# A change to a kernel

A Trainium2 kernel in raw Bass. Each change is traced through the code before it is run; then its result is given, and at the end why.

## The inputs

From the reference program:

~~~python
D_MODEL = 1024
BATCH = 1
SEQ = 128
DEPTH = 2
DEC_BATCH = 1
DEC_SEQ = 256
PAST_LEN = 128
GRID_W = 64
N_EVEN = (DEPTH + 1) // 2
N_ODD = DEPTH // 2
CONV_DIM = 512
CONV_K = 3
POOL_WINDOWS = (2, 4, 8, 16)
N_POOL = 4
POOL_DIM = 512
POOL_GROUP = POOL_DIM // N_POOL
EVEN_IN = 3 * CONV_DIM + POOL_DIM
EVEN_MIX = CONV_DIM + POOL_DIM
N_HEADS = 8
QK_NOPE = 128
QK_ROPE = 64
QK_HEAD = QK_NOPE + QK_ROPE
V_DIM = 128
Q_RANK = 384
KV_RANK = 256
ROPE_THETA = 10000.0
Q_BLOCK = 128
FNET_GROUPS = 4
FNET_GROUP_DIM = 64
FNET_DIM = FNET_GROUPS * FNET_GROUP_DIM
ODD_IN = Q_RANK + KV_RANK + QK_ROPE + FNET_DIM
ODD_MIX = N_HEADS * V_DIM + FNET_DIM
D_FF = 2816
N_EXPERTS = 8
TOP_K = 2
D_FF_EXPERT = 1792
ALPHA = (2 * DEPTH) ** 0.25
BETA = (8 * DEPTH) ** -0.25
LN_EPS = 1e-5
RMS_EPS = 1e-6
kernel_name = "hybrid_diffusion_prefix_trunk_step"
~~~

The reference program's inputs, by name, type and shape:

~~~text
x_prompt: float32 [1, 128, 1024]
x_sample: float32 [1, 256, 1024]
cache_ckv: float32 [1, 1, 128, 256]
cache_kpe: float32 [1, 1, 128, 64]
c: float32 [1, 1024]
c_ctx: float32 [1024]
ada_w: float32 [2, 1024, 6144]
ada_b: float32 [2, 6144]
ln_g: float32 [2, 2, 1024]
ln_b: float32 [2, 2, 1024]
ev_w_in: float32 [1, 1024, 2048]
ev_conv_w: float32 [1, 3, 512]
ev_pool_w: float32 [1, 4, 128, 128]
ev_pool_scale: float32 [1, 512]
ev_w_out: float32 [1, 1024, 1024]
ffn_w_gate: float32 [1, 1024, 2816]
ffn_w_up: float32 [1, 1024, 2816]
ffn_w_down: float32 [1, 2816, 1024]
od_w_in: float32 [1, 1024, 960]
od_q_norm: float32 [1, 384]
od_kv_norm: float32 [1, 256]
od_w_q_b: float32 [1, 384, 1536]
od_w_kv_b: float32 [1, 256, 2048]
od_fnet_w: float32 [1, 256, 256]
od_w_out: float32 [1, 1280, 1024]
moe_router: float32 [1, 1024, 8]
moe_w_gate: float32 [1, 8, 1024, 1792]
moe_w_up: float32 [1, 8, 1024, 1792]
moe_w_down: float32 [1, 8, 1792, 1024]
~~~

## The kernel

This version passes the check below. Parts that the changes do not touch are left out, as marked.

~~~python
from contextlib import ExitStack
import numpy as np
import concourse.bass as bass
from concourse import mybir
F32 = mybir.dt.float32
F32R = mybir.dt.float32r
I32 = mybir.dt.int32
ALU = mybir.AluOpType
ACT = mybir.ActivationFunctionType
AX = mybir.AxisListType
P = 128
D = 1024
KD = D // P
SEQ, DEC, PAST = 128, 256, 128
TOK = SEQ + DEC
NG = TOK // P
# ... lines 17 to 28 left out
NE = 8
# ... lines 30 to 36 left out
NPANEL = 6 * D // PANEL
UCOL = 256
UNITS_FF = FF // UCOL
UNITS_E = FFE // UCOL
CODES = 3 * NE
# ... lines 42 to 44 left out
    at, out = 0, {}
# ... lines 46 to 49 left out
def base_constants():
    n = np.arange(P)
    row = lambda v: np.tile(np.asarray(v, np.float32)[None, :], (P, 1))
    cand = [(e, r) for e in range(NE) for r in (1, 2)]
    return columns([
# ... lines 55 to 58 left out
        ("expert", row(np.tile(np.arange(NE), NG))),
        ("item", row(np.arange(TABLE))),
        ("cand_code", row([e + NE * r for e, r in cand])),
        ("cand_expert", row([e for e, _ in cand])),
        ("base", row([j if j < NE else 0 for j in range(TABLE)])),
# ... lines 64 to 88 left out
def pool_counts():
    out = np.zeros((NPOOL, TOK), np.float32)
    for w, win in enumerate(WINDOWS):
        at = 0
# ... lines 93 to 103 left out
        n, at = self.n, self.n % RING
# ... lines 105 to 110 left out
class Ring:
    def __init__(self):
        self.landed, self.used, self.units = [0] * 4, [0] * 4, {}
    def unit(self, name, slot, dmas):
        before = self.used[slot]
        self.landed[slot] += 16 * dmas
        self.used[slot] += 1
# ... lines 118 to 125 left out
def plan():
    r = Ring()
    for p in range(NPANEL):
        r.unit(("ada", p), p % 4, 1)
# ... lines 130 to 133 left out
    for n, at in ((8, 2), (9, 3), (10, 1), (11, 2)):
        r.unit(("ada", n), at, 1)
    before_ff = list(r.used)
    for name, at in ((("ada", 12), 1), (("odin", 0), 2), (("odin", 1), 3), (("ada", 13), 0)):
        r.unit(name, at, 1)
    pair = (list(r.landed), list(r.used))
    for i in range(NH // 2):
        r.unit(("pair", i), 3, PAIR_DMAS)
    for name, at in ((("odout", 0), 1), (("odout", 1), 2), (("ada", 15), 3), (("ada", 14), 1)):
# ... lines 143 to 149 left out
def build(nc, x_prompt, x_sample, cache_ckv, cache_kpe, c, c_ctx, ada_w, ada_b, ln_g, ln_b, ev_w_in, ev_conv_w,
          ev_pool_w, ev_pool_scale, ev_w_out, ffn_w_gate, ffn_w_up, ffn_w_down, od_w_in, od_q_norm, od_kv_norm,
          od_w_q_b, od_w_kv_b, od_fnet_w, od_w_out, moe_router, moe_w_gate, moe_w_up, moe_w_down,
          base_rows, odd_rows, dft_rows, pool_inv, y_prompt, y_sample, new_ckv, new_kpe):
    ctx = ExitStack()
    with ctx:
        def sb(name, shape, dt=F32):
            return ctx.enter_context(nc.sbuf_tensor("sb_" + name, shape, dt))
        def sem(name):
            return ctx.enter_context(nc.semaphore(name))
        gate_rows = nc.dram_tensor("gate_rows", (DEPTH, 4, D), F32, kind="Internal").ap()
        WR = sb("ring", [P, 4, SLOT])
# ... lines 162 to 164 left out
        AS = nc.alloc_sbuf_tensor_at("sb_split_acts", [P, SLOT], F32R, offset=ring_at + 12 * SLOT)
        X = sb("x", [P, NG, D])
        HT = sb("ht", [P, KD, TOK])
        GB = sb("gate_rows", [P, 2, D])
        LG = sb("ln_gain", [P, D])
        LB = sb("ln_bias", [P, D])
        T = sb("temp", [P, D])
        CST = sb("constants", [P, BASE_ROWS.shape[1]])
        MT = sb("mod_cols", [P, DEPTH, 6 * KD, 2])
        ROWS = sb("rows", [NROWS, P])
        BROWS = sb("mod_bias_rows", [DEPTH * 6 * KD, P])
        COLS = sb("cols", [P, NROWS])
        BCOLS = sb("mod_bias", [P, DEPTH * 6 * KD])
# ... lines 178 to 183 stand in the diff
        scratch_at = nc.sbuf_base - 4 * SCRATCH
        PS = ctx.enter_context(nc.psum_tensor("ps", [P, 8, 512], F32))
        def cst(name, rows=P):
            at, n = BASE[name]
            return CST[0:rows, at:at + n]
        ident = cst("ident")
        def carve(*parts):
            at, out = 0, []
            for n in parts:
                out.append(SCR[:, at:at + n])
                at += n
            assert at <= SCRATCH, at
            return out
        ZW, UW = SEQ + DEC + 4, SEQ + DEC + 32
        UX, UB, Z, UP, ICNT, SA, SBB, CV, MIX, PW = carve(
            4 * TOK, 4 * TOK, 4 * ZW, 4 * UW, 4 * TOK, UW, UW, ZW, 8 * TOK, 4 * P)
# ... lines 200 to 205 left out
        SIL, HF = carve(TOK, TOK)
        HFS = nc.alloc_sbuf_tensor_at("sb_split_hidden", [P, 2, 2, TOK], F32R, offset=scratch_at + 4 * 1024)
        HX = AS[:, :].rearrange("p (s k n) -> p s k n", s=2, k=KD)
        (U, KDUP, CK, QHT, CKT, KPT, OC, FNW, GT, AT) = carve(
            NG * ODD_IN, 4 * P, KVR, 3 * TOK, 2 * 512, 512, ODD_ROWS.shape[1], 2 * FD, 2 * TOK, 4992)
        DC = AT[:, 2304:2304 + DFT_ROWS.shape[1]]
        KVN = AT[:, 3600:3600 + KVR]
        U, KDUP, QHT, CKT, FNW, GT = (r4(a, n) for a, n in ((U, NG), (KDUP, 4), (QHT, 3), (CKT, 2), (FNW, 2), (GT, 2)))
        FA = r4(AT[:, 0:2 * 768], 2)
        FT = r4(AT[:, 1536:1536 + 2 * TOK], 2)
        cut = np.cumsum([0, 2 * TOK, TOK, 256, 1024, 1024, 2 * TOK, 2 * TOK])
        QN, QP, RT, KT, VV, PB, PTB = (AT[:, int(a):int(b)] for a, b in zip(cut[:-1], cut[1:]))
# ... lines 218 to 225 stand in the diff
        YS = AS[:, 2 * D + 2 * UCOL:4 * D + 2 * UCOL].rearrange("p (s n) -> p s n", s=2)
        PT = AS[:, 4 * D + 2 * UCOL:4 * D + 2 * UCOL + TOK]
        landed = [sem(f"landed{s}") for s in range(4)]
        used = [sem(f"used{s}") for s in range(4)]
        names = """cst_in rows_in x_in stored lnp_in pw_in icnt_in oddc_in cache_in kvn_in
            fnw_in rout_in out_done kv_out rows_t cols_ready sc_ready mm_a mm_b st_a st_b cols_t cols_done mt_ready
            xt_t ht_a ht_d u_ps u_act u_dve z_pad mix_conv pp_ready pm_ps mix_pool y_ps var_ready sd_ready ln_x
            g_ps up_ps sil ff_h odi_ps odu ssq odn kd_ready odt_ps odt_a rot_ps kpt_ready f1_ps fa f2_ps ft
            f3_ps gt pj_ps pj_a pj_d qrot_ps qp_ready s_ps nmax e_done p_ready pt_ps pt_ready o_ps o_ready
            lg_ps hkt_ps hk d_ready ex_ready m_ready pos_ps tab_ready pos_ready
            gu_ps esil eh t_ps yd ysb y_lo x_last pg_ready ptt_ps pt_sb cb_ps cb_done mp_ready disp_ps xe_done
            gates_t gates_out x_full hi_done lo_done w_used hx_hi hx_lo fh_hi fh_lo xe_hi eht_hi eht_lo
            dve_chain act_chain pool_chain""".split()
        s = {n: sem(n) for n in names}
        (cst_in, rows_in, x_in, stored, lnp_in, pw_in, icnt_in, oddc_in, cache_in, kvn_in,
         fnw_in, rout_in, out_done, kv_out, rows_t, cols_ready, sc_ready, mm_a, mm_b, st_a, st_b, cols_t, cols_done, mt_ready,
         xt_t, ht_a, ht_d, u_ps, u_act, u_dve, z_pad, mix_conv, pp_ready, pm_ps, mix_pool, y_ps, var_ready, sd_ready,
         ln_x, g_ps, up_ps, sil, ff_h, odi_ps, odu, ssq, odn, kd_ready, odt_ps, odt_a, rot_ps, kpt_ready,
         f1_ps, fa, f2_ps, ft, f3_ps, gt, pj_ps, pj_a, pj_d, qrot_ps, qp_ready, s_ps, nmax, e_done, p_ready, pt_ps,
         pt_ready, o_ps, o_ready, lg_ps, hkt_ps, hk, d_ready, ex_ready, m_ready, pos_ps, tab_ready, pos_ready,
         gu_ps, esil, eh, t_ps, yd, ysb, y_lo, x_last, pg_ready, ptt_ps, pt_sb, cb_ps, cb_done, mp_ready, disp_ps,
         xe_done, gates_t, gates_out, x_full, hi_done, lo_done, w_used, hx_hi, hx_lo, fh_hi, fh_lo, xe_hi, eht_hi, eht_lo,
         dve_chain, act_chain, pool_chain) = (s[n] for n in names)
        raw_in = [sem(f"raw_in{r}") for r in range(RING)]
        ring, ring_before_ff, pair_base = plan()
# ... lines 251 to 270 left out
        MIXER_PANELS = -(-2 * D // PANEL)
        COMBOS = [(h, qt) for h in range(2) for qt in range(NG)]
        NC6 = len(COMBOS)
# ... lines 274 to 280 left out
        def more_items(eng):
            eng.wait_ge(tab_ready, 1)
            return eng.value_load(TAB[0:1, 0:1], min_val=NE - 1, max_val=TABLE - 4)
# ... lines 284 to 286 left out
        def _(sp):
            def free(name):
                sl, _, before = ring.units[name]
                if before:
                    sp.wait_ge(used[sl], before)
# ... lines 292 to 302 left out
            def gate_up_piece(piece, gate, up, more=0):
# ... lines 304 to 306 left out
                sp.dma_start(dst[:, :, 0:UCOL], gate).then_inc(raw_in[at], 16)
                sp.dma_start(dst[:, :, UCOL:2 * UCOL], up).then_inc(raw_in[at], 16)
# ... lines 309 to 316 left out
            def ff_gate_up(piece, u, c):
                cols = bass.ds(u * UCOL, UCOL)
                gate_up_piece(piece, fg[:, 2 * c:2 * c + 2, cols], fu[:, 2 * c:2 * c + 2, cols], more=int(c == 0))
            def ff_down(piece, u, b):
                down_piece(piece, fd[:, bass.ds(u, 1), b, :])
            def moe_gate_up(piece, e, u, c, more=0):
                one, rows, cols = bass.ds(e, 1), slice(2 * c * P, (2 * c + 2) * P), slice(u * UCOL, (u + 1) * UCOL)
                gate_up_piece(piece, moe_w_gate[0, one, rows, cols].rearrange("e (k p) n -> p (e k) n", p=P),
                              moe_w_up[0, one, rows, cols].rearrange("e (k p) n -> p (e k) n", p=P), more)
# ... lines 326 to 336 left out
            def ada(n):
                l, p = divmod(n, NPANEL)
                load(("ada", n), ada_w[l, :, p * PANEL:(p + 1) * PANEL])
            sp.dma_start(CST[:, :], base_rows).then_inc(cst_in, 16)
            sp.wait_ge(rows_in, 128)
            for n in range(NPANEL):
                ada(n)
# ... lines 344 to 350 left out
            for n in (8, 9):
                ada(n)
            sp.wait_ge(used[0], ring_before_ff[0])
            for c in range(4):
                ff_gate_up(FF_FIRST[c], 0, c)
            for n in (10, 11):
                ada(n)
# ... lines 358 to 366 left out
            ada(12)
            for t in range(2):
                load(("odin", t), od_w_in[0, :, t * 480:(t + 1) * 480])
            ada(13)
            qb = od_w_q_b[0].rearrange("(k p) (h c) -> p k h c", p=P, h=NH)
            kvb = od_w_kv_b[0].rearrange("(k p) (h c) -> p k h c", p=P, h=NH)
            with sp.Fori(0, NH // 2) as i:
                sp.wait_ge(used[3], i + pair_base[1][3])
# ... lines 375 to 387 left out
            sp.wait_ge(used[0], ring.used[0])
            for c in range(4):
                moe_gate_up(E_FIRST[c], 0, 0, c)
            ada(15)
            ada(14)
            moe_item(0, 0, 1)
            more = more_items(sp)
            with sp.Fori(0, more) as j:
                e = sp.value_load(TAB[0:1, bass.ds(j + 2 + TABLE, 1)], min_val=0, max_val=NE - 1)
                e_next = sp.value_load(TAB[0:1, bass.ds(j + 3 + TABLE, 1)], min_val=0, max_val=NE - 1)
# ... lines 398 to 403 left out
            sp.wait_ge(kv_out, 32)
        @block.gpsimd
        def _(pool):
# ... lines 407 to 421 left out
            def gain_bias(done):
                pool.wait_ge(lnp_in, 48 * (done + 1))
                for g in range(NG if done < 2 * DEPTH - 1 else 1):
                    pool.wait_ge(ln_x, NG * done + g + 1)
                    if done < 2 * DEPTH - 1:
                        pool.wait_ge(xt_t, 2 * NG * (done + 1) + 2 * g + 2)
                    ch(pool.tensor_tensor(X[:, g, :], X[:, g, :], LG[:, :], ALU.mult))
# ... lines 429 to 434 stand in the diff
            pool.wait_ge(icnt_in, 16)
            pool.wait_ge(z_pad, 2)
            for g, win in enumerate(WINDOWS):
                pool.wait_ge(u_act, g + 1)
                src, width, step, bufs = UP[:, g, :], UW, 1, (SA, SBB)
                while step < win:
                    width -= step
# ... lines 442 to 447 left out
                for tok, at, n in SEGU:
                    last = pool.tensor_tensor(PP[:, g, tok:tok + n], PP[:, g, tok:tok + n], UP[:, g, at:at + n], ALU.subtract)
# ... lines 450 to 465 left out
            for p in range(2 * NG):
                g, b = divmod(p, 2)
                if p == 0:
                    pool.wait_ge(odu, 2 * NG)
                last = pool.tensor_copy(KDUP[:, g if g == 0 else g + 1, b * ROPE:(b + 1) * ROPE],
                                        U[:, g, QR + KVR:QR + KVR + ROPE])
            last.then_inc(kd_ready, 1)
# ... lines 473 to 481 stand in the diff
            gain_bias(3)
        @block.scalar
        def _(act):
            act.dma_start(ROWS[19:27, :], c_ctx.rearrange("(t p) -> t p", p=P)).then_inc(rows_in, 16)
            act.dma_start(ROWS[27:35, :], latent_cond).then_inc(rows_in, 16)
            act.dma_start(ROWS[0:12, :], ev_conv_w[0].rearrange("k (t p) -> (k t) p", p=P)).then_inc(rows_in, 16)
# ... lines 488 to 501 left out
            def modulate(st):
                l, j = divmod(st, 2)
                act.wait_ge(mt_ready, st) if st else act.wait_ge(cols_done, MIXER_PANELS)
                for q in (0, 1, 2, 3, 5):
                    g, half = divmod(q, 2)
                    cond = min(g, 1)
                    act.wait_ge(xt_t, 2 * NG * st + q + 1)
                    for b in range(4):
                        k = half * 4 + b
                        last = nc.scalar.activation(HT[:, k, g * P:(g + 1) * P], PS[:, q, b * P:(b + 1) * P], ACT.Identity,
                                                    scale=MT[:, l, (3 * j + 1) * KD + k, cond:cond + 1],
                                                    bias=MT[:, l, 3 * j * KD + k, cond:cond + 1])
                    last.then_inc(ht_a, 1)
            modulate(0)
            for t in range(12):
                act.wait_ge(u_ps, t + 1)
                if t >= 4:
                    dst = (UX, UB)[t // 4 - 1]
                    nc.scalar.copy(dst[:, t % 4, :], PS[:, t % 4, 0:TOK]).then_inc(u_act, 1)
# ... lines 521 to 525 left out
            for g in range(NPOOL):
                act.wait_ge(pm_ps, g + 1)
                nc.scalar.activation(MIX[:, 4 + g, :], PS[:, 6 + g % 2, 0:TOK], ACT.Identity,
                                     scale=COLS[:, 12 + g:13 + g]).then_inc(mix_pool, 1)
            sqrt_ln(1)
            modulate(1)
# ... lines 532 to 536 left out
                nc.scalar.copy(WS[:, at, 0, :], RAW[:, at, :]).then_inc(hi_done, 1)
            def ff_hidden(f, b):
                act.wait_ge(g_ps, f + 1)
                nc.scalar.activation(SIL, PS[:, 6, 0:TOK], ACT.Silu).then_inc(sil, 1)
                act.wait_ge(ff_h, f + 1)
                nc.scalar.copy(HFS[:, b, 0, :], HF).then_inc(fh_hi, 1)
            act.wait_ge(ht_d, 2)
# ... lines 544 to 552 stand in the diff
            ff_hidden(1, 1)
            with act.Fori(0, FF_ITERS) as i:
                for b in range(2):
                    for c in range(RING):
                        high(ff_piece(i * 2 + b, c), ff_used(i * 2 + b, c))
                    ff_hidden(i * 4 + (2 + 2 * b), 0)
                    ff_hidden(i * 4 + (3 + 2 * b), 1)
            high(FF_LAST, FF_LAST_USED)
            sqrt_ln(4)
            modulate(2)
# ... lines 563 to 577 left out
            for q in range(6):
                act.wait_ge(odt_ps, q + 1)
                if q < 3:
                    ins = nc.scalar.activation(QHT[:, q, :], PS[:, q, 0:TOK], ACT.Identity, scale=COLS[:, 16 + q:17 + q])
# ... lines 582 to 585 left out
                ins.then_inc(odt_a, 1)
            act.wait_ge(o_ready, 1)
            with act.Fori(0, NH // 2) as i:
                for q in range(3):
                    act.wait_ge(pj_ps, i * 7 + q + 1)
                    nc.scalar.copy(QN[:, q, :] if q < 2 else QP, PS[:, q, 0:TOK]).then_inc(pj_a, 1)
                for cc in range(NC6 + 2):
# ... lines 593 to 598 stand in the diff
                    if cc >= 2:
                        b = cc - 2
                        n = P * (keys(COMBOS[b][1])[1] - keys(COMBOS[b][1])[0])
                        act.wait_ge(pt_ps, i * NC6 + b + 1)
# ... lines 603 to 608 stand in the diff
                nc.scalar.copy(HK[:, g, half * 512:(half + 1) * 512], PS[:, 1 + q, :]).then_inc(hk, 1)
            act.wait_ge(d_ready, 1)
            nc.scalar.activation(MS[:, 3:6], MS[:, 0:3], ACT.Exp).then_inc(ex_ready, 1)
            def dispatched(i):
                act.wait_ge(disp_ps, i + 1)
                nc.scalar.copy(XES[:, 0, :], PS[:, 4:6, :].rearrange("p a n -> p (a n)")).then_inc(xe_hi, 1)
            def y_out(i):
                act.wait_ge(yd, i)
                nc.scalar.copy(YS[:, 0, :], PS[:, 2:4, :].rearrange("p a n -> p (a n)")).then_inc(ysb, 1)
            def item(i, first):
                for u in range(UNITS_E):
                    v = i * UNITS_E + u
                    act.wait_ge(gu_ps, v + 1)
                    nc.scalar.activation(ESIL, PS[:, 0, 0:UCOL], ACT.Silu).then_inc(esil, 1)
# ... lines 623 to 629 left out
                    nc.scalar.copy(EHS[:, 0, :], PS[:, 1, 0:UCOL]).then_inc(eht_hi, 1)
# ... lines 631 to 633 left out
            for at in (1, 2):
                act.wait_ge(used[at], ring.used[at])
            for c in range(4):
                high(E_FIRST[c], None)
            act.wait_ge(used[3], ring.used[3])
# ... lines 639 to 645 left out
        def _(dve):
# ... lines 647 to 659 left out
            ch(last)
            def ada(group, between={}):
                def cols(n):
                    l, p = divmod(n, NPANEL)
                    k = PANEL // P
                    at = l * 6 * KD + p * k
                    dve.wait_ge(cols_t, n + 1)
# ... lines 667 to 678 stand in the diff
                        between[n]()
                cols(group[-1])
                for n in GATES_AT.get(group[-1], ()):
                    a = slice(2 * (n % 2), 2 * (n % 2) + 2)
                    dve.wait_ge(gates_t, GATES_AT[group[-1]][-1] + 1)
                    if n >= 2:
                        dve.wait_ge(stored, 16 * (n - 1))
                    V.tensor_copy(GS[:, a, :], PS[0:KD, 6, 256 * (n % 2):256 * (n % 2) + 256].rearrange("k (a p) -> k a p", a=2))\
                        .then_inc(gates_out, 1)
                for st in FOLDS_AT.get(group[-1], ()):
                    l, j = divmod(st, 2)
                    dve.wait_ge(cols_done, group[-1] + 1)
                    lg, lb = (COLS[:, at + (st - 1) * KD:at + st * KD].unsqueeze(2).broadcast_to([P, KD, 2]) for at in (35, 67))
                    shift, scale = (MT[:, l, (3 * j + i) * KD:(3 * j + i + 1) * KD, :] for i in range(2))
                    tmp = T[:, 0:2 * KD].rearrange("p (k c) -> p k c", c=2)
                    ch(V.tensor_tensor(tmp, scale, lb, ALU.mult))
                    ch(V.tensor_tensor(shift, shift, tmp, ALU.add))
                    V.tensor_tensor(scale, scale, lg, ALU.mult).then_inc(mt_ready, 1)
# ... lines 697 to 704 left out
            def layer_norm(st, n_sd, y_of):
# ... lines 706 to 717 left out
                def normalise(g):
# ... lines 719 to 721 left out
                    V.tensor_scalar(x, x, SM[:, 28 + 2 * g:29 + 2 * g], SM[:, 2 * g + 1:2 * g + 2], ALU.subtract, ALU.mult)\
# ... lines 723 to 737 left out
            def modulate(st):
                l, j = divmod(st, 2)
                dve.wait_ge(mt_ready, st) if st else dve.wait_ge(cols_done, MIXER_PANELS)
                dve.wait_ge(xt_t, 2 * NG * st + 5)
                for k in range(4):
                    last = V.tensor_scalar(HT[:, k, 2 * P:3 * P], PS[:, 4, k * P:(k + 1) * P],
                                           MT[:, l, (3 * j + 1) * KD + k, 1:2], MT[:, l, 3 * j * KD + k, 1:2],
                                           ALU.mult, ALU.add)
                last.then_inc(ht_d, 1)
            ada(range(NPANEL), {3: lambda: modulate(0)})
# ... lines 748 to 754 left out
            for ct in range(4):
                w = ZW - 2
                tap = lambda k: COLS[:, 4 * k + ct:4 * k + ct + 1]
                if ct:
                    dve.wait_ge(mix_conv, ct)
                ch(V.tensor_scalar(CV[:, 0:w], Z[:, ct, 0:w], tap(0), None, ALU.mult))
                ch(V.scalar_tensor_tensor(CV[:, 0:w], Z[:, ct, 1:1 + w], tap(1), CV[:, 0:w], ALU.mult, ALU.add))
                ch(V.scalar_tensor_tensor(CV[:, 0:w], Z[:, ct, 2:2 + w], tap(2), CV[:, 0:w], ALU.mult, ALU.add))
                for tok, at, n in SEGZ:
# ... lines 764 to 770 stand in the diff
                V.tensor_tensor(WS[:, at, 1, :], RAW[:, at, :], WS[:, at, 0, :].bitcast(F32), ALU.subtract)\
                    .then_inc(lo_done, 1)
            def ff_hidden(f, b):
                dve.wait_ge(sil, f + 1)
                dve.wait_ge(up_ps, f + 1)
                if not (isinstance(f, int) and f == 0):
                    dve.wait_ge(fh_lo, f)
# ... lines 778 to 786 stand in the diff
            ff_hidden(1, 1)
            with dve.Fori(0, FF_ITERS) as i:
                for b in range(2):
                    for c in range(RING):
                        low(ff_piece(i * 2 + b, c))
                    ff_hidden(i * 4 + (2 + 2 * b), 0)
                    ff_hidden(i * 4 + (3 + 2 * b), 1)
            low(FF_LAST)
            layer_norm(1, 4, y_psum(1))
            modulate(2)
            ada([12])
# ... lines 798 to 818 left out
            for g in range(NG):
                for b in range(FG):
                    j = g * FG + b
                    part = U[:, g, f0 + b * FGD:f0 + (b + 1) * FGD]
                    last = V.tensor_scalar(part, part, T[:, 100 + 6 * j:101 + 6 * j], SM[:, 88 + j:89 + j],
                                           ALU.subtract, ALU.mult)
            last.then_inc(odn, 1)
            ada([13])
# ... lines 827 to 839 left out
            for j in range(2):
                dve.wait_ge(f2_ps, j + 1)
                V.tensor_copy(FT[:, j, :], PS[:, 4 + j, 0:TOK]).then_inc(ft, 1)
            for j in range(2):
                dve.wait_ge(f3_ps, j + 1)
                V.tensor_copy(GT[:, j, :], PS[:, j, 0:TOK]).then_inc(gt if j == 0 else o_ready, 1)
            per = 2 + NC6 * 2
            base = ch.n
            with dve.Fori(0, NH // 2) as i:
                ch.n = i * per + base
                for q in range(3, 7):
                    dve.wait_ge(pj_ps, i * 7 + q + 1)
                    dst = KT[:, q - 3, :] if q < 5 else VV[:, 2 * (q - 5):2 * (q - 5) + 2, :].rearrange("p a n -> p (a n)")
                    V.tensor_copy(dst, PS[:, q, :]).then_inc(pj_d, 1)
# ... lines 854 to 860 stand in the diff
                        dve.wait_ge(s_ps, i * NC6 + cc + 1)
                        ch(V.reduce_max(mx, PS[:, cc % 2, 0:n], AX.X))
                        V.tensor_scalar(nm, mx, -SCALE, None, ALU.mult).then_inc(nmax, 1)
                    if 1 <= cc <= NC6:
                        b = cc - 1
                        n = P * (keys(COMBOS[b][1])[1] - keys(COMBOS[b][1])[0])
                        den = SM[:, 106 + b % 2:107 + b % 2]
                        dve.wait_ge(e_done, i * NC6 + b + 1)
# ... lines 869 to 876 stand in the diff
                                      PS[:, 4 + b % 2:5 + b % 2, 0:P]).then_inc(o_ready, 1)
            ch.n = base + per * (NH // 2)
            layer_norm(2, 8, y_psum(2))
            ada([14])
            modulate(3)
            b3 = lambda a: a.unsqueeze(2).broadcast_to([P, NG, NE])
            cut = iter(range(8, 900, 24))
            take = lambda: MS[:, next(cut) + 4:][:, 0:24].rearrange("p (g e) -> p g e", g=NG)
            L, EQ, VI, K1, K2, L2, G, G2, M, PMX = (take() for _ in range(10))
            small = MS[:, 270:300]
# ... lines 887 to 892 stand in the diff
                ch(V.tensor_tensor(EQ, src, b3(m), ALU.is_equal))
                ch(V.scalar_tensor_tensor(VI, EQ, -100.0, eidx, ALU.mult, ALU.add))
                ch(V.tensor_reduce(im, VI, AX.X, ALU.min))
                ch(V.tensor_tensor(k, VI, b3(im), ALU.is_equal))
            best(L, m1, K1)
            ch(V.scalar_tensor_tensor(L2, K1, -1e30, L, ALU.mult, ALU.add))
            best(L2, m2, K2)
            V.tensor_tensor(M, K1, K2, ALU.add).then_inc(m_ready, 1)
            V.tensor_tensor(MS[:, 0:3], m2, m1, ALU.subtract).then_inc(d_ready, 1)
            V.memset(YACC.rearrange("p a n -> p (a n)"), 0.0).then_inc(cb_done, 1)
            dve.wait_ge(ex_ready, 1)
            ch(V.tensor_scalar(w1, MS[:, 3:6], 1.0, None, ALU.add))
            ch(V.reciprocal(w1, w1))
            ch(V.tensor_tensor(w2, MS[:, 3:6], w1, ALU.mult))
# ... lines 907 to 909 left out
            ada([15])
# ... lines 911 to 913 left out
            posa = POSA.rearrange("p (r e g) -> p r e g", r=3, e=NE)
            ga = GA.rearrange("p (r e g) -> p r e g", r=3, e=NE)
# ... lines 916 to 919 left out
            row = lambda at, n: MS[0:1, at:at + n]
# ... lines 921 to 926 left out
            ch(V.scalar_tensor_tensor(IX, PF, float(NE), EX, ALU.add, ALU.mult))
# ... lines 928 to 930 left out
            ch(V.tensor_scalar(TF[:, 0:1], PF[:, 15:16], float(NE - 1), None, ALU.add))
# ... lines 932 to 941 left out
            def one_hot(dst, i, signal):
                code = dve.value_load(TAB[0:1, bass.ds(i + 1, 1)] if not isinstance(i, int) else TAB[0:1, i + 1:i + 2],
                                      min_val=0, max_val=CODES - 1)
                for g in range(NG):
                    at = bass.ds(code * NG + g, 1)
                    last = V.tensor_scalar(dst[:, g, :], cst("iota"), POSA[:, at], None, ALU.is_equal)
                last.then_inc(signal, 1)
                return code
            def turned(i):
                dve.wait_ge(ptt_ps, i)
                V.tensor_copy(PT[:, :], PS[:, 6, 0:TOK]).then_inc(pt_sb, 1)
                dve.wait_ge(ysb, i)
                V.tensor_tensor(YS[:, 1, :], PS[:, 2:4, :].rearrange("p a n -> p (a n)"), YS[:, 0, :].bitcast(F32),
                                ALU.subtract).then_inc(y_lo, 1)
            def combined(j, q, code):
                g, half = divmod(q, 2)
                y = YACC[:, g, half * 512:(half + 1) * 512]
                dve.wait_ge(cb_ps, j * 2 * NG + q + 1)
                V.scalar_tensor_tensor(y, PS[:, 6 + q % 2, :], GA[:, bass.ds(code * NG + g, 1)], y, ALU.mult, ALU.add)\
                    .then_inc(cb_done, 1)
            def dispatched(i):
                dve.wait_ge(xe_hi, i + 1)
                V.tensor_tensor(XES[:, 1, :], PS[:, 4:6, :].rearrange("p a n -> p (a n)"), XES[:, 0, :].bitcast(F32),
                                ALU.subtract).then_inc(xe_done, 1)
            def item(i, first, j=0):
                dve.wait_ge(disp_ps, i + 1)
                one_hot(PM, i + 1, mp_ready)
                code = None if first else one_hot(PG, j, pg_ready)
                for u in range(UNITS_E):
                    v = i * UNITS_E + u
                    dve.wait_ge(esil, v + 1)
                    V.tensor_tensor(EH, ESIL, PS[:, 0, UCOL:2 * UCOL], ALU.mult).then_inc(eh, 1)
# ... lines 974 to 980 left out
                    V.tensor_tensor(EHS[:, 1, :], PS[:, 1, 0:UCOL], EHS[:, 0, :].bitcast(F32), ALU.subtract)\
# ... lines 982 to 989 left out
            one_hot(PM, 0, mp_ready)
# ... lines 991 to 996 left out
            code = one_hot(PG, more, pg_ready)
# ... lines 998 to 1002 left out
            layer_norm(3, 11, lambda g: YACC[:, g, :])
        @block.tensor
        def _(pe):
            mm, tr = nc.tensor.matmul, nc.tensor.transpose
# ... lines 1007 to 1011 left out
            def ada(group, after=None, between={}):
                def turn(n):
                    pe.wait_ge(st_a, n + 1)
                    pe.wait_ge(st_b, n + 1)
                    for k in range(PANEL // P):
                        last = tr(PS[:, 7, 384 + 2 * k:386 + 2 * k], STG[:, n % 2, k * P:(k + 1) * P], ident[0:2, 0:2])
                        if k == 0:
                            release(last, ("ada", n))
                    last.then_inc(cols_t, 1)
                for n in group:
                    w = slot(("ada", n)).rearrange("p (k n) -> p k n", k=KD)
                    wait_unit(pe, ("ada", n))
                    if n:
                        pe.wait_ge(st_a, n)
                    for h in range(2):
                        if h and n > group[0]:
                            pe.wait_ge(cols_done, n)
                        for k in range(KD):
                            if (h, k) == (0, 4) and n > group[0]:
                                turn(n - 1)
                            last = mm(PS[0:2, 6 + h, 0:384], SC[:, k, :], w[:, k, h * 384:(h + 1) * 384],
                                      start=(k == 0), stop=(k == KD - 1))
                            if (n, h, k) == (group[0], 0, 0) and after:
                                release(last, after)
                        last.then_inc((mm_a, mm_b)[h], 1)
                    if n in between:
                        between[n]()
                turn(group[-1])
                pe.wait_ge(cols_done, group[-1] + 1)
                for n in GATES_AT.get(group[-1], ()):
                    l, j = divmod(n, 2)
                    for cond in range(2):
                        at = (2 * j + cond) * P
                        last = tr(PS[0:KD, 6, at:at + P], MT[:, l, (3 * j + 2) * KD:(3 * j + 3) * KD, cond], ident)
                    last.then_inc(gates_t, 1)
            def release(ins, name):
                ins.then_inc(used[ring.units[name][0]], 1)
            def x_turned(st, after=None):
                for q in range(2 * NG):
# ... lines 1051 to 1058 left out
                    last.then_inc(xt_t, 1)
# ... lines 1060 to 1063 left out
            ada(range(NPANEL), between={3: lambda: x_turned(0)})
            h_ready(0)
            for t in range(16):
# ... lines 1067 to 1071 left out
                for k in range(KD):
                    last = mm(PS[:, t % 4, 0:TOK], w[:, k, (t % 4) * P:(t % 4 + 1) * P], HT[:, k, :],
# ... lines 1074 to 1077 left out
                if t == 11:
                    pe.wait_ge(pw_in, 16)
                    for g in range(NPOOL):
# ... lines 1081 to 1083 left out
                        mm(PS[:, 6 + g % 2, 0:TOK], PW[:, g, :], PP[:, g, :], start=True, stop=True).then_inc(pm_ps, 1)
            def project_out(units, per, lhs, ready, after=None):
                n = len(units) * per
                for k in range(n):
                    w = slot(units[k // per])[:, 0:per * D].rearrange("p (k n) -> p k n", k=per)
# ... lines 1089 to 1091 left out
                    for g in range(NG):
                        for h in range(2):
                            last = mm(PS[:, 2 * g + h, :], lhs(k)[:, g * P:(g + 1) * P], w[:, k % per, h * 512:(h + 1) * 512],
# ... lines 1095 to 1108 left out
            ada(range(8, 12), ("evout", 1), {8: lambda: x_turned(1)})
            h_ready(1)
            def product(out, left, right, start, stop):
                (lh, ll), (rh, rl) = left, right
                first = mm(out, lh, rh, start=start, stop=False)
                mm(out, lh, rl, start=False, stop=False)
                return first, mm(out, ll, rh, start=False, stop=stop)
            def halves(buf, *at):
                return buf[(slice(None), 0) + at], buf[(slice(None), 1) + at]
            def gate_up_w(piece, k, cols):
                at = (k % 2) * 2 * UCOL
                return tuple(WS[:, piece[1], part, at + cols.start:at + cols.stop] for part in range(2))
            def down_w(piece, h):
                return tuple(WS[:, piece[1], part, h * 512:(h + 1) * 512] for part in range(2))
            def ff_gate_up(f, b, four):
                if not (isinstance(f, int) and f == 0):
                    pe.wait_ge(ff_h, f)
                for j, sig in enumerate((g_ps, up_ps)):
                    for k in range(KD):
                        if (b, j, k % 2) == (0, 0, 0):
                            pe.wait_ge(lo_done, four[k // 2][0] + 1)
                        if isinstance(f, int) and (f, j) == (0, 0):
                            pe.wait_ge(hx_lo, k + 1)
                        cols = slice(j * UCOL + b * P, j * UCOL + (b + 1) * P)
                        _, last = product(PS[:, 6 + j, 0:TOK], gate_up_w(four[k // 2], k, cols), halves(HX, k),
# ... lines 1134 to 1164 left out
            ada([12])
            h_ready(2)
            for q in range(2 * NG):
# ... lines 1168 to 1171 left out
                for k in range(KD):
                    last = mm(PS[:, q, 0:480], HT[:, k, g * P:(g + 1) * P], w[:, k, :], start=(k == 0), stop=(k == KD - 1))
# ... lines 1174 to 1194 left out
            ada([13], ("odin", 1), {13: latents_turned})
            pe.wait_ge(oddc_in, 32)
            pe.wait_ge(odt_a, 6)
            mm(PS[:, 6, 0:DEC], odc("rot"), KPT[:, 2 * P:4 * P], start=True, stop=True).then_inc(rot_ps, 1)
# ... lines 1199 to 1201 left out
            for j in range(2):
                cols = slice(f0 + j * P, f0 + (j + 1) * P)
                mm(PS[:, 2 * j, 0:256], U[:, 0, cols], dft("prompt"), start=True, stop=True).then_inc(f1_ps, 1)
                for k in range(2):
                    last = mm(PS[:, 2 * j + 1, :], U[:, 1 + k, cols], dl[:, k, :], start=(k == 0), stop=(k == 1))
                last.then_inc(f1_ps, 1)
            for j in range(2):
                pe.wait_ge(fa, 2 * j + 2)
                for lo, n, a in ((0, SEQ, 0), (SEQ, DEC, 256)):
                    mm(PS[:, 4 + j, lo:lo + n], odc("chan_cos"), FA[:, j, a:a + n], start=True, stop=False)
                    last = mm(PS[:, 4 + j, lo:lo + n], odc("chan_nsin"), FA[:, j, a + n:a + 2 * n], start=False, stop=True)
# ... lines 1213 to 1215 left out
            for j in range(2):
                for k in range(2):
                    last = mm(PS[:, j, 0:TOK], FNW[:, k, j * P:(j + 1) * P], FT[:, k, :], start=(k == 0), stop=(k == 1))
# ... lines 1219 to 1224 left out
            with pe.Fori(0, NH // 2) as i:
                pe.wait_ge(landed[3], i * 16 * PAIR_DMAS + (pair_base[0][3] + 16 * PAIR_DMAS))
                pe.wait_ge(o_ready, i * NC6 + 1)
                for h in range(2):
                    for k in range(3):
                        last = mm(PS[:, h, 0:TOK], wq[:, k, h, :], QHT[:, k, :], start=(k == 0), stop=(k == 2))
                    last.then_inc(pj_ps, 1)
                for k in range(3):
                    last = mm(PS[:, 2, 0:TOK], wp[:, k, :], QHT[:, k, :], start=(k == 0), stop=(k == 2))
                last.then_inc(pj_ps, 1)
                for h in range(2):
                    for k in range(2):
                        last = mm(PS[:, 3 + h, :], wk[:, k, h, :], CKT[:, k, :], start=(k == 0), stop=(k == 1))
                    last.then_inc(pj_ps, 1)
                for kg in range(4):
                    for k in range(2):
                        last = mm(PS[:, 5 + kg // 2, (kg % 2) * 256:(kg % 2 + 1) * 256], CKT[:, k, kg * P:(kg + 1) * P],
                                  wv[:, k, :], start=(k == 0), stop=(k == 1))
                    if kg % 2:
                        last.then_inc(pj_ps, 1)
                pe.wait_ge(pj_a, i * 3 + 3)
# ... lines 1246 to 1252 stand in the diff
                        if cc >= 2:
                            pe.wait_ge(e_done, i * NC6 + cc - 1)
                        first = mm(PS[:, cc % 2, 0:hi - lo], QN[:, h, qt * P:(qt + 1) * P], KT[:, h, lo:hi],
                                   start=True, stop=False)
                        if cc == 0:
# ... lines 1258 to 1272 stand in the diff
                        if b >= 2:
                            pe.wait_ge(o_ready, i * NC6 + b)
                        for j in range(hi - lo):
                            last = mm(PS[:, 4 + b % 2, 0:P], VV[:, lo + j, h * P:(h + 1) * P], PTB[:, b % 2, j * P:(j + 1) * P],
                                      start=(j == 0), stop=(j == hi - lo - 1))
                        last.then_inc(o_ps, 1)
            def attn_ready(k):
                if k == 0:
                    pe.wait_ge(o_ready, NC6 * NH // 2 + 1)
                    pe.wait_ge(gt, 1)
            project_out([("odout", 0), ("odout", 1)], 5, lambda k: HT[:, k, :] if k < 8 else GT[:, k - 8, :], attn_ready)
# ... lines 1284 to 1293 stand in the diff
                g, half = divmod(q, 2)
                for b in range(4):
                    last = tr(PS[:, 1 + q, b * P:(b + 1) * P], HT[:, half * 4 + b, g * P:(g + 1) * P], ident)
                last.then_inc(hkt_ps, 1)
            pe.wait_ge(hk, 2 * NG)
            ada([15])
            pe.wait_ge(m_ready, 1)
            mask = MS[:, 8 + 4 + 8 * 24:8 + 4 + 9 * 24].rearrange("p (g e) -> p g e", g=NG)
            for g in range(NG + 1):
                for b in range(min(g + 1, NG)):
                    m = cst("before") if b == g else cst("ones")
                    last = mm(PS[:, 0, g * NE:(g + 1) * NE], m, mask[:, b, :], start=(b == 0), stop=(b == min(g, NG - 1)))
# ... lines 1306 to 1309 left out
            def dispatch(i):
# ... lines 1311 to 1313 left out
                for k in range(KD):
                    for g in range(NG):
                        last = mm(PS[:, 4 + k // 4, (k % 4) * P:(k % 4 + 1) * P], HK[:, g, k * P:(k + 1) * P], PM[:, g, :],
                                  start=(g == 0), stop=(g == NG - 1))
                last.then_inc(disp_ps, 1)
            def gate_up(i, u):
                if not (isinstance(i, int) and i == 0 and u == 0):
                    pe.wait_ge(eh, i * UNITS_E + u)
                for k in range(KD):
# ... lines 1323 to 1328 left out
                    _, last = product(PS[:, 0, :], halves(XES, slice(k * P, (k + 1) * P)),
                                      gate_up_w(piece, k, slice(0, 2 * UCOL)), k == 0, k == KD - 1)
# ... lines 1331 to 1349 left out
            def turn_selection(i):
                pe.wait_ge(pg_ready, i)
                for g in range(NG):
                    last = tr(PS[:, 6, g * P:(g + 1) * P], PG[:, g, :], ident)
# ... lines 1354 to 1356 left out
            def combine(i, j, chunks):
# ... lines 1358 to 1360 left out
                for q in chunks:
# ... lines 1362 to 1364 left out
                    for part in range(2):
                        last = mm(PS[:, 6 + q % 2, :], PT[:, g * P:(g + 1) * P], YS[:, part, half * 512:(half + 1) * 512],
                                  start=(part == 0), stop=(part == 1))
                    last.then_inc(cb_ps, 1)
            def item(i, first, j=0):
                for u in range(UNITS_E):
# ... lines 1371 to 1384 left out
                    for b in range(2):
                        last = tr(PS[:, 1, b * P:(b + 1) * P], EH[:, b * P:(b + 1) * P], ident)
# ... lines 1387 to 1397 left out
_INS = ["x_prompt", "x_sample", "cache_ckv", "cache_kpe", "c", "c_ctx", "ada_w", "ada_b", "ln_g", "ln_b", "ev_w_in",
        "ev_conv_w", "ev_pool_w", "ev_pool_scale", "ev_w_out", "ffn_w_gate", "ffn_w_up", "ffn_w_down", "od_w_in",
        "od_q_norm", "od_kv_norm", "od_w_q_b", "od_w_kv_b", "od_fnet_w", "od_w_out", "moe_router", "moe_w_gate",
        "moe_w_up", "moe_w_down"]
_OUTS = [(1, SEQ, D), (1, DEC, D), (1, 1, SEQ, KVR), (1, 1, SEQ, ROPE)]
# ... lines 1403 to 1417 left out
~~~

## The check

Each version is built for the chip and then run in the instruction-level simulator with its race detector on. The run must end, and the outputs must be finite and agree with the reference within bounds. A version can fail by a data race, a semaphore race, a deadlock, NaN or inf, wrong values, a read of memory that it has not written, or a refusal by the build. The simulator fills memory that was never written with NaN and refuses most reads of bytes that still belong to an earlier tile.

## Change 1, to the kernel above

~~~diff
--- before.py
+++ after.py
@@ -178,6 +178,7 @@
         SC = sb("silu_cond", [P, KD, 2])
         STG = sb("mod_stage", [2, 2, PANEL])
         GS = sb("gate_stage", [KD, 4, P])
+        ROUT = sb("router", [P, KD, NE])
         SM = sb("small", [P, 160])
         TAB = sb("item_table", [1, 1 + 2 * TABLE], I32)
         SCR = sb("scratch", [P, SCRATCH])
@@ -218,8 +219,8 @@
         QN, KT, VV, PB, PTB = (r4(a, n) for a, n in ((QN, 2), (KT, 2), (VV, 4), (PB, 2), (PTB, 2)))
         odc = lambda name: OC[:, ODD[name][0]:ODD[name][0] + ODD[name][1]]
         dft = lambda name: DC[:, DFT[name][0]:DFT[name][0] + DFT[name][1]]
-        (HK, YACC, PM, PG, ESIL, EH, POSA, GA, ROUT, MS) = carve(
-            NG * D, NG * D, TOK, TOK, UCOL, UCOL, CODES * NG, CODES * NG, KD * NE, 900)
+        (HK, YACC, PM, PG, ESIL, EH, POSA, GA, MS) = carve(
+            NG * D, NG * D, TOK, TOK, UCOL, UCOL, CODES * NG, CODES * NG, 900)
         HK, YACC, PM, PG = (r4(a, n) for a, n in ((HK, NG), (YACC, NG), (PM, NG), (PG, NG)))
         XES = AS[:, 0:2 * D].rearrange("p (s n) -> p s n", s=2)
         EHS = AS[:, 2 * D:2 * D + 2 * UCOL].rearrange("p (s n) -> p s n", s=2)
@@ -429,6 +430,7 @@
                     pool.tensor_tensor(X[:, g, :], X[:, g, :], LB[:, :], ALU.add).then_inc(x_full, 1)
             pool.dma_start(PW, ev_pool_w[0].rearrange("g c d -> c g d")).then_inc(pw_in, 16)
             pool.dma_start(ICNT, pool_inv.partition_broadcast(P)).then_inc(icnt_in, 16)
+            pool.dma_start(ROUT[:, :, :], moe_router[0].rearrange("(k p) e -> p k e", p=P)).then_inc(rout_in, 16)
             store_gate(0)
             store_gate(1)
             ln_params(0, 0)
@@ -473,9 +475,6 @@
             pool.wait_ge(odn, 2)
             pool.dma_start(new_ckv[0, 0], U[:, 0, QR:QR + KVR]).then_inc(kv_out, 16)
             pool.dma_start(new_kpe[0, 0], U[:, 0, QR + KVR:QR + KVR + ROPE]).then_inc(kv_out, 16)
-            pool.wait_ge(xt_t, 4 * 2 * NG)
-            pool.dma_start(ROUT.rearrange("p (k e) -> p k e", k=KD),
-                           moe_router[0].rearrange("(k p) e -> p k e", p=P)).then_inc(rout_in, 16)
             gain_bias(2)
             store_gate(3)
             ln_params(1, 1)
@@ -544,9 +543,10 @@
             act.wait_ge(ht_a, 10)
             for k in range(KD):
                 if k == 0:
-                    for at in (1, 2, 3):
-                        act.wait_ge(used[at], ring_before_ff[at])
+                    act.wait_ge(used[3], ring_before_ff[3])
                 nc.scalar.copy(HX[:, 0, k, :], HT[:, k, :]).then_inc(hx_hi, 1)
+            for at in (1, 2):
+                act.wait_ge(used[at], ring_before_ff[at])
             for c in range(5):
                 high(FF_FIRST[c], None)
             ff_hidden(0, 0)
@@ -593,6 +593,8 @@
                     if cc < NC6:
                         n = P * (keys(COMBOS[cc][1])[1] - keys(COMBOS[cc][1])[0])
                         act.wait_ge(nmax, i * NC6 + cc + 1)
+                        if cc >= 2:
+                            act.wait_ge(pt_ps, i * NC6 + cc - 1)
                         nc.scalar.activation(PB[:, cc % 2, 0:n], PS[:, cc % 2, 0:n], ACT.Exp, scale=SCALE,
                                              bias=SM[:, 104 + cc % 2:105 + cc % 2],
                                              accum_out=SM[:, 106 + cc % 2:107 + cc % 2]).then_inc(e_done, 1)
@@ -603,6 +605,7 @@
                         nc.scalar.copy(PTB[:, b % 2, 0:n], PS[:, 2 + b % 2, 0:n]).then_inc(pt_ready, 1)
             sqrt_ln(8)
             modulate(3)
+            act.wait_ge(kv_out, 32)
             for q in range(2 * NG):
                 g, half = divmod(q, 2)
                 act.wait_ge(hkt_ps, q + 1)
@@ -667,12 +670,12 @@
                     V.tensor_tensor(MT[:, l, p * k:(p + 1) * k, :], PS[:, 7, 384:384 + 2 * k].rearrange("p (k c) -> p k c", c=2),
                                     BCOLS[:, at:at + k].unsqueeze(2).broadcast_to([P, k, 2]), ALU.add).then_inc(cols_done, 1)
                 for n in group:
+                    if n > group[0]:
+                        cols(n - 1)
                     dve.wait_ge(mm_a, n + 1)
                     if n >= 2:
                         dve.wait_ge(cols_t, n - 1)
                     V.tensor_copy(STG[:, n % 2, 0:384], PS[0:2, 6, 0:384]).then_inc(st_a, 1)
-                    if n > group[0]:
-                        cols(n - 1)
                     dve.wait_ge(mm_b, n + 1)
                     V.tensor_copy(STG[:, n % 2, 384:768], PS[0:2, 7, 0:384]).then_inc(st_b, 1)
                     if n in between:
@@ -764,7 +767,11 @@
                     last = V.tensor_tensor(MIX[:, ct, tok:tok + n], CV[:, at - 1:at - 1 + n], UB[:, ct, tok:tok + n], ALU.mult)
                 last.then_inc(mix_conv, 1)
             layer_norm(0, 1, y_psum(0))
-            ada(range(8, 12), {8: lambda: modulate(1)})
+            def split_h():
+                for k in range(KD):
+                    dve.wait_ge(hx_hi, k + 1)
+                    V.tensor_tensor(HX[:, 1, k, :], HT[:, k, :], HX[:, 0, k, :].bitcast(F32), ALU.subtract).then_inc(hx_lo, 1)
+            ada(range(8, 12), {8: lambda: modulate(1), 10: split_h})
             def low(piece):
                 n, at, _ = piece
                 dve.wait_ge(hi_done, n + 1)
@@ -778,9 +785,6 @@
                 V.tensor_tensor(HF, SIL, PS[:, 7, 0:TOK], ALU.mult).then_inc(ff_h, 1)
                 dve.wait_ge(fh_hi, f + 1)
                 V.tensor_tensor(HFS[:, b, 1, :], HF, HFS[:, b, 0, :].bitcast(F32), ALU.subtract).then_inc(fh_lo, 1)
-            for k in range(KD):
-                dve.wait_ge(hx_hi, k + 1)
-                V.tensor_tensor(HX[:, 1, k, :], HT[:, k, :], HX[:, 0, k, :].bitcast(F32), ALU.subtract).then_inc(hx_lo, 1)
             for c in range(5):
                 low(FF_FIRST[c])
             ff_hidden(0, 0)
@@ -854,7 +858,7 @@
                 dve.wait_ge(pj_a, i * 3 + 3)
                 dve.wait_ge(qrot_ps, i + 1)
                 rope(QP[:, P:3 * P], PS[:, 7, 0:DEC], qp_ready)
-                for cc in range(NC6 + 3):
+                for cc in range(NC6 + 4):
                     if cc < NC6:
                         n = P * (keys(COMBOS[cc][1])[1] - keys(COMBOS[cc][1])[0])
                         mx, nm = SM[:, 108 + cc % 2:109 + cc % 2], SM[:, 104 + cc % 2:105 + cc % 2]
@@ -869,8 +873,8 @@
                         ch(V.reciprocal(SM[:, 110 + b % 2:111 + b % 2], den))
                         V.tensor_scalar(PB[:, b % 2, 0:n], PB[:, b % 2, 0:n], SM[:, 110 + b % 2:111 + b % 2], None,
                                         ALU.mult).then_inc(p_ready, 1)
-                    if cc >= 3:
-                        b = cc - 3
+                    if cc >= 4:
+                        b = cc - 4
                         h, qt = COMBOS[b]
                         dve.wait_ge(o_ps, i * NC6 + b + 1)
                         V.tensor_copy(HT[:, bass.ds(i * 2 + h, 1), qt * P:(qt + 1) * P],
@@ -887,6 +891,7 @@
             m1, m2, im, w1, w2 = (small[:, 3 * j:3 * j + 3] for j in range(5))
             eidx = cst("expert").rearrange("p (g e) -> p g e", g=NG)
             dve.wait_ge(lg_ps, 1)
+            dve.wait_ge(kv_out, 32)
             ch(V.tensor_copy(L, PS[:, 0, 0:24].rearrange("p (g e) -> p g e", g=NG)))
             def best(src, m, k):
                 ch(V.tensor_reduce(m, src, AX.X, ALU.max))
@@ -1246,7 +1251,7 @@
                 mm(PS[:, 7, 0:DEC], odc("rot"), QP[:, P:3 * P], start=True, stop=True).then_inc(qrot_ps, 1)
                 pe.wait_ge(pj_d, i * 4 + 4)
                 pe.wait_ge(qp_ready, i + 1)
-                for cc in range(NC6 + 2):
+                for cc in range(NC6 + 3):
                     if cc < NC6:
                         h, qt = COMBOS[cc]
                         lo, hi = (P * v for v in keys(qt))
@@ -1258,15 +1263,15 @@
                             first.then_inc(used[3], 1)
                         mm(PS[:, cc % 2, 0:hi - lo], QP[h * ROPE:(h + 1) * ROPE, qt * P:(qt + 1) * P],
                            KPT[h * ROPE:(h + 1) * ROPE, lo:hi], start=False, stop=True).then_inc(s_ps, 1)
-                    if 1 <= cc <= NC6:
-                        b = cc - 1
+                    if 2 <= cc < NC6 + 2:
+                        b = cc - 2
                         lo, hi = keys(COMBOS[b][1])
                         pe.wait_ge(p_ready, i * NC6 + b + 1)
                         for j in range(hi - lo):
                             last = tr(PS[:, 2 + b % 2, j * P:(j + 1) * P], PB[:, b % 2, j * P:(j + 1) * P], ident)
                         last.then_inc(pt_ps, 1)
-                    if cc >= 2:
-                        b = cc - 2
+                    if cc >= 3:
+                        b = cc - 3
                         h, qt = COMBOS[b]
                         lo, hi = keys(qt)
                         pe.wait_ge(pt_ready, i * NC6 + b + 1)
@@ -1284,10 +1289,9 @@
             ada([14], ("odout", 1), {14: lambda: x_turned(3)})
             h_ready(3)
             pe.wait_ge(rout_in, 16)
-            rw = ROUT.rearrange("p (k e) -> p k e", k=KD)
             for g in range(NG):
                 for k in range(KD):
-                    last = mm(PS[:, 0, g * NE:(g + 1) * NE], HT[:, k, g * P:(g + 1) * P], rw[:, k, :],
+                    last = mm(PS[:, 0, g * NE:(g + 1) * NE], HT[:, k, g * P:(g + 1) * P], ROUT[:, k, :],
                               start=(k == 0), stop=(k == KD - 1))
             last.then_inc(lg_ps, 1)
             for q in range(2 * NG):
~~~

### Trace

**Step 1. The hunks in order.**
- New SBUF tensor `ROUT` [128, 8, 8], 256 bytes per partition. `ROUT` leaves the third `carve`, so `MS` moves down 64 elements.
- pool: the router DMA moves to the start. The later DMA and its `xt_t` 24 wait go.
- act, FFN entry: the HX copies wait only `used[3]`. `used[1]` and `used[2]` are waited for after them.
- act, attention: `pt_ps` is awaited before the exp for `cc >= 2`.
- act and dve: `kv_out` 32 is awaited before the MoE scratch writes.
- dve `ada`: `cols(n - 1)` precedes the `mm_a` wait. `split_h` runs inside `ada` at n = 10.
- Attention: PE transposes at b = cc-2 and multiplies by V at b = cc-3. dve evacuates at b = cc-4. Loop ends become NC6+3 and NC6+4.
- PE router matmul reads `ROUT[:, k, :]`.

**Step 2. Who fills ROUT before PE reads it?** The single writer is `pool.dma_start(ROUT[:, :, :], ...).then_inc(rout_in, 16)`, with shape [p, k, e] on both sides and dtype F32. PE keeps `pe.wait_ge(rout_in, 16)`, and one DMA gives the full 16. The tensor no longer overlaps scratch, so the early landing overwrites nothing. The operand is `[128, 8]` in SBUF, legal as a moving operand.

**Step 3. Does the allocation shift break fixed addresses?** `ROUT` is made before `SCR`, and `scratch_at = nc.sbuf_base - 4 * SCRATCH` is evaluated after it, so HFS follows the shift as long as SCR stays last. The lines between and SCRATCH itself are partly left out. Growth is 256 bytes; the total cannot be formed because the constant tables' widths are hidden. The third carve shrinks.

**Step 4. Does the new MS range cover live bytes?** The sizes before MS sum to 3072+3072+384+384+256+256+72+72 = 7568, so MS is 7568..8468. In the odd layout this region belongs to late items such as GT, with OC's width unseen. GT's last reader is PE's `project_out`, before the router matmuls in PE order. The shift is closed by `dve.wait_ge(lg_ps, 1)`.

**Step 5. What did the removed pool wait protect?** `xt_t` 24 preceded `gain_bias(2)`. That function waits `2 * NG * 3 + 2 * g + 2`, thus 20, 22, 24 for g = 0, 1, 2, before changing each X group. `store_gate(3)` and `ln_params(1, 1)` still follow the last of these. The other effect is on U: the two `kv_out` DMAs read U[:, 0, 384..703], inside HK's 0..3071. act now has `act.wait_ge(kv_out, 32)` before the HK copies; 32 is the sum of both DMAs, so no partial count can satisfy it. Pool issues those DMAs after `odn`, and nothing they wait for lies behind act's new wait. YACC starts at 3072, beyond those bytes.

**Step 6. Can moving `cols` stall ada?** Trip n = 1: PE waits `st_a` 1, runs h = 0 for k = 0..3 into bank 6, then `turn(0)` needs `st_a` 1 and `st_b` 1, both given by dve in n = 0. `cols_t` reaches 1; dve's `cols(0)` reads bank 7 and gives `cols_done` 1. PE finishes h = 0, giving `mm_a` 2, and waits `cols_done` 1 before bank 7's h = 1. dve then copies bank 6. Nothing in `cols(0)` needs `st_a` 2. Last trip n = 7 is the same with 7 and 8. STG[n % 2] is rewritten after `cols_t` n-1, still waited. Bank 7 alternates strictly: `st_b`, `turn`, `cols_done`, h = 1. For n = 3, `modulate(0)` needs `cols_done` 3, given by `cols(2)` at the top of that trip.

**Step 7. Can `split_h` at n = 10 deadlock?** It waits `hx_hi` 1..8. act needs `ht_d` 2 (dve `modulate(1)` at n = 8), `ht_a` 10, and `used[3]`. Slot 3's last unit before the FFN is ada 9, released by `turn(9)`, which PE issues inside ada 10 at h = 0, k = 4 and which needs `st_b` 10 from n = 9. So none of them needs `mm_a` 11. Had act still awaited `used[1]` and `used[2]` first, dve would block `st_a` 12; those waits now follow all eight copies, so `hx_hi` does not depend on them.

**Step 8. Is slot 3 free, and are WS slots guarded?** AS sits at byte offset 12 × SLOT, which is slot 3, and HX is 2·8·384 = 6144 elements, equal to 8·768. The release rides a transpose after every ada 9 matmul, so its completion covers their reads. SP's next slot 3 load is `odin` 1, after the FFN. The WS copies in `high` still follow `used[1]` and `used[2]`, now placed directly above them. `hx_lo` is still awaited by PE per k.

**Step 9. Attention order, by hand, NC6 = 6, i = 0.**
- cc = 0, 1: PE makes scores into banks 0 and 1; dve gives `nmax`; act gives exp into PB[0], PB[1].
- cc = 2: PE waits `e_done` 1, makes score 2, then waits `p_ready` 1 (dve trip 1) and transposes b = 0: `pt_ps` 1. act's exp 2 waits `pt_ps` 1, then copies b = 0 to PTB[0].
- cc = 3: score 3 waits `e_done` 2; transpose 1; then V product b = 0 on `pt_ready` 1.
- cc = 5: V product b = 2 waits `o_ready` 2, which is the initial 1 plus copy 0. dve makes copy 0 at its trip 4, having needed `o_ps` 1 from PE trip 3.
- cc = 7: transpose b = 5; cc = 8: V product b = 5; dve trip 9: copy 5.

Each wait points to an earlier trip or an earlier item of the same trip, so no cycle forms. dve's `ch` calls stay two per combo, matching `per`.

**Step 10. Buffers reused in that order.** PB[cc % 2] and its accumulator are rewritten by exp cc only after transpose cc-2, closed by the new `act.wait_ge(pt_ps, i * NC6 + cc - 1)`. Bank 2+b%2: transpose b is PE trip b+2, while V product b-2 in trip b+1 already awaited act's copy b-2. PTB[b % 2]: act copies b after transpose b, which follows V product b-2 on PE. Banks 4 and 5 are closed by `o_ready`. At i = 1, exp 0 writes PB[0], last read by transpose 4; act awaited `pt_ps` 6 for copy 5. PE's `o_ready` 7 frees banks 4 to 6 before projections, and score banks 0 and 1 were emptied before V product 5 could run.

**Step 11. Weighing.** No fault was found. The riskiest new access is act's early write of HX into slot 3, closed by `act.wait_ge(used[3], ring_before_ff[3])`; next is the PB reuse under the deeper pipeline, closed by the new `pt_ps` wait. What remains is the unseen space total and hidden lines. The forecast is a pass.

Verdict before the run: it passes the check (chance of passing: 89 in 100).

### Result

The version passed the check.

## Why change 1 passed

A near version failed with a data race:

~~~text
RaceCondition: Single-core race (core 0)
WRITE(sb_scratch) without proper synchronization with prior op READ(sb_scratch) that updates kv_out to 16, but this WRITE only waited on kv_out >= 0. The prior op is SDMA packets on SWDGE queue 0 (qPoolDynamic) engines 0,1,2,3,4,5,6,7,8,9,10,11,12,13,14,15 (#22 on engine 0).
Prior Instruction I-1000 :  PL DMACopy wait:S[odn]>=2 out=[dt.float32@out_2_set:[[256, 128], [1, 256]]] in=[dt.float32@sb_scratch_set+384:[[13600, 128], [1, 256]]] queue=qPoolDynamic mode=Copy oob_is_err=True cce_op=AluOpType.bypass single_packet=False ant_dge_precooked=False  update:S[kv_out]+=16
[cut]
~~~

From that version to this one:

~~~diff
--- before.py
+++ after.py
@@ -606,4 +606,5 @@
             sqrt_ln(8)
             modulate(3)
+            act.wait_ge(kv_out, 32)
             for q in range(2 * NG):
                 g, half = divmod(q, 2)
@@ -891,4 +892,5 @@
             eidx = cst("expert").rearrange("p (g e) -> p g e", g=NG)
             dve.wait_ge(lg_ps, 1)
+            dve.wait_ge(kv_out, 32)
             ch(V.tensor_copy(L, PS[:, 0, 0:24].rearrange("p (g e) -> p g e", g=NG)))
             def best(src, m, k):
~~~

The pass could most easily have broken at scratch reuse. The first `kv_out` DMA reads `U[:, 0, QR:QR + KVR]`, scratch elements 384..639; the second reads 640..703. The MoE carve puts `HK` at 0..3071, so act's `nc.scalar.copy(HK[:, g, half * 512:(half + 1) * 512], ...)` overwrites both.

In the earlier kernel pool issued the `ROUT` DMA after both, and PE awaited `rout_in` 16 before the router matmuls and `hkt_ps`. The skill's DMA page says a semaphore write lands after every earlier write of its engine, and that a completed descriptor implies earlier ones finished reading. That chain likely ordered the reads; how the checker credits it is not printed. Moving the DMA to pool's start removes it: `rout_in` then says nothing about `kv_out`.

The near version's message shows the result: a scratch write that "only waited on kv_out >= 0" against the DMA at `sb_scratch_set+384`. It does not print the writer; act's HK copy is likely, since its bytes overlap. `act.wait_ge(kv_out, 32)` before those copies closes it: 32 is both DMAs' full increments, so no partial count passes. The rule is from the skill's DMA page: only the full increment shows completion. Chip behaviour of the near version is not run.

The trace in hindsight. The forecast was right. Step 5 decided it: U's bytes lie inside HK and `kv_out` 32 closes them. One attribution in it is false: "The other effect is on U" is said of the removed `xt_t` wait. That wait makes pool wait for PE and never ordered the reads; the moved `ROUT` DMA likely did, through `rout_in`. Steps 1 and 3 also miscount: the `carve` that `ROUT` leaves, the one that makes `HK`, is the fourth printed call, not the third. The other recounted numbers hold, among them 7568 for `MS` and `o_ready` 7. Steps 3 and 4 leaned on left-out lines, the space total and OC's width; the pass settles that the build fits.

To carry over. When a DMA is moved earlier on its queue, list the earlier DMAs whose completion its semaphore had implied, and check that each later overwrite of their source is still ordered after them, as here by a wait on their own full count.
